# A change to a kernel

A Trainium2 kernel in raw Bass for eight cores. Each change is traced through the code before it is run; then its result is given, and at the end why.

## The inputs

From the reference program:

~~~python
D_MODEL = 1024
BATCH = 8
SEQ = 2048
DEPTH = 1
DEC_BATCH = 128
DEC_SEQ = 8
N_MEM = 256
D_A = 384
D_B = 384
N_XHEADS = 4
XHEAD_DIM = 64
D_X = N_XHEADS * XHEAD_DIM
D_MIX = D_A + D_B + D_X
CONV_A = 3
CONV_B = 31
SPLIT_SIZES = (D_A, D_A, D_A, D_A, D_B, D_B, D_B, D_X, D_X)
D_IN = 4 * D_A + 3 * D_B + 2 * D_X
EPS = 1e-6
def setup_inputs(seed: int = 0) -> dict:
    key = jax.random.key(seed)
    ks = jax.random.split(key, 24)
    f32 = jnp.float32
    nrm = lambda k, shape, s: jax.random.normal(k, shape, f32) * s
    return {
        "x_prompt": nrm(ks[0], (BATCH, SEQ, D_MODEL), 1.0),
        "x_sample": nrm(ks[1], (DEC_BATCH, DEC_SEQ, D_MODEL), 1.0),
        "state_conv_a": nrm(ks[2], (DEPTH, DEC_BATCH, CONV_A - 1, D_A), 1.0),
        "state_conv_b": nrm(ks[3], (DEPTH, DEC_BATCH, CONV_B - 1, D_B), 0.5),
        "cache_mem_k": nrm(ks[4], (DEPTH, DEC_BATCH, N_MEM, N_XHEADS, XHEAD_DIM), 1.0),
        "cache_mem_v": nrm(ks[5], (DEPTH, DEC_BATCH, N_MEM, N_XHEADS, XHEAD_DIM), 1.0),
        "mem_prompt": nrm(ks[6], (BATCH, N_MEM, D_MODEL), 1.0),
        "g_norm": 1.0 + nrm(ks[7], (DEPTH, D_MODEL), 0.02),
        "w_in": nrm(ks[8], (DEPTH, D_MODEL, D_IN), D_MODEL ** -0.5),
        "w_conv_a": nrm(ks[9], (DEPTH, CONV_A, D_A), CONV_A ** -0.5),
        "b_conv_a": nrm(ks[10], (DEPTH, D_A), 0.01),
        "w_conv_b": nrm(ks[11], (DEPTH, CONV_B, D_B), CONV_B ** -0.5),
        "b_conv_b": nrm(ks[12], (DEPTH, D_B), 0.01),
        "ln_g": 1.0 + nrm(ks[13], (DEPTH, D_B), 0.02),
        "ln_b": nrm(ks[14], (DEPTH, D_B), 0.01),
        "w_out": nrm(ks[15], (DEPTH, D_MIX, D_MODEL), D_MIX ** -0.5),
        "g_mem": 1.0 + nrm(ks[16], (DEPTH, D_MODEL), 0.02),
        "w_mem_k": nrm(ks[17], (DEPTH, D_MODEL, D_X), D_MODEL ** -0.5),
        "w_mem_v": nrm(ks[18], (DEPTH, D_MODEL, D_X), D_MODEL ** -0.5),
        "g_final": 1.0 + nrm(ks[19], (D_MODEL,), 0.02),
    }
~~~

## The kernel

This version passes the check below. Parts that the changes do not touch are left out, as marked.

~~~python
import numpy as np
import concourse.bass as bass
import concourse.mybir as mybir
from concourse.bass_utils import run_bass_kernel_spmd
from contextlib import ExitStack
F32 = mybir.dt.float32
BF16 = mybir.dt.bfloat16
AF = mybir.ActivationFunctionType
ALU = mybir.AluOpType
AXX = mybir.AxisListType.X
EPS = 1e-6
NCORES = 8
# ... lines 13 to 24 left out
S = "s"
OUT = [(b, t) for b in (0, 1, 2) for t in range(4)] + [(S, 0)] + [(3, t) for t in range(4)]
NO = {k: i for i, k in enumerate(OUT)}
# ... lines 28 to 60 left out
    def wait_ge(self, sem, n):
        if n > self.seen.get(sem.name, 0):
            self.seen[sem.name] = n
            self.engine.wait_ge(sem, n)
def build_nc():
# ... lines 66 to 84 left out
    yp = dout("yp", (2048, 1024))
    ys = dout("ys", (128, 1024))
# ... lines 87 to 97 left out
    with ExitStack() as es:
# ... lines 99 to 174 left out
        v_xh, v_ht, v_resid, v_norm, v_win, v_mem = sem("x_scaled"), sem("h_copy"), sem("resid"), sem("y_norm"), sem("w_cast_dve"), sem("mem_v")
# ... lines 176 to 185 left out
        d_y = [sem("dma_y%d" % i) for i in range(4)]
# ... lines 187 to 197 left out
        def x_res(k):
            n = NO[k]
            return stg[:, n % 4, :], d_res[n % 4], 16 * (n // 4 + 1)
# ... lines 201 to 215 left out
        def bank_read(k):
# ... lines 217 to 247 left out
            if s == "out":
                return v_resid, 2 * NO[k[1:3]] + k[3] + 1
# ... lines 250 to 279 left out
        def tensor_program(pe):
# ... lines 281 to 357 left out
            def out_proj(b, tiles):
                o = outT_s if b == S else outT
                for grp in (tiles,):
                    banks = {(t, half): free_bank(on, "out", b, t, half) for t in grp for half in range(2)}
                    on.wait_ge(d_wout, 16)
                    for ks in ((0, 1, 6, 7), (2, 3, 4, 5)):
                        for t in grp:
                            for half in range(2):
                                for k in ks:
                                    if b == S:
# ... lines 368 to 458 left out
            for b in range(4):
# ... lines 460 to 471 left out
                if b == 3:
                    out_proj(S, (0,))
# ... lines 474 to 544 left out
        def scalar_program(act):
# ... lines 546 to 626 left out
            def conv_out(b, j):
# ... lines 628 to 637 left out
                if j == 2 and b:
                    on.wait_ge(c_sq2, NO[b - 1, 3] + 1)
# ... lines 640 to 646 left out
            def out_square(b, t):
                n = NO[b, t]
# ... lines 649 to 653 left out
                if b != S:
                    on.wait_ge(*full("lnst", b))
                act.activation(out=yq[2], in_=x_res((b, t))[0], func=AF.Square, accum_out=ss2[:, n % 4:n % 4 + 1]).then_inc(c_sq2, 1)
# ... lines 657 to 721 left out
            for b in range(4):
# ... lines 723 to 728 left out
                if b == 3:
                    out_square(S, 0)
# ... lines 731 to 775 left out
        def vector_program(dve):
# ... lines 777 to 788 left out
            def copy_h(kind, b, t):
# ... lines 790 to 796 left out
                if kind == "s":
                    dst = hT_s[:]
                else:
                    dst = hT[b % 2][:, :, t * 128:(t + 1) * 128]
                    if b >= 2:
                        on.wait_ge(*full("bg", b - 2, 2))
                dve.tensor_tensor(out=dst, in0=src, in1=cst[:, C_GN:C_GN + 8].unsqueeze(2).to_broadcast([128, 8, 128]), op=ALU.mult).then_inc(v_ht, 1)
# ... lines 804 to 904 left out
            def out_norm(b, t):
                n = NO[b, t]
                x = x_res((b, t))[0]
                on.wait_ge(d_gfin, 16)
                on.wait_ge(g_rs2, n + 1)
                for h in LAST_HALVES if (b, t) == (3, 3) else (slice(0, 1024),):
                    dve.scalar_tensor_tensor(out=x[:, h], in0=x[:, h], scalar=rs2[:, n % 4:n % 4 + 1], in1=gfin[:, h], op0=ALU.mult,
                                             op1=ALU.mult).then_inc(v_norm, 1)
            def out_resid(b, t):
                x, s, v = x_res((b, t))
# ... lines 915 to 1001 left out
            for b in range(4):
# ... lines 1003 to 1010 left out
                if b == 3:
                    out_resid(S, 0)
                    out_norm(S, 0)
# ... lines 1014 to 1073 left out
                    copy_h(*nxt[1])
                    scale_x(*nxt[3])
                for jx in range(2):
                    attn_out(b, jx)
                on.wait_ge(g_lnr, b + 1)
                ln_nb(lnt, v_lnnb)
                conv_a(b, 1)
                if g0 is not None:
                    score_max_s(g0 + 1)
                ln_elem(b)
                if nxt:
                    copy_h(*nxt[2])
                for k in nxt[4:]:
                    scale_x(*k)
                if g0 is not None:
                    norm_p_s(g0 + 1)
                out_b(b, 0)
                conv_a(b, 2)
                out_b(b, 1)
                out_b(b, 2)
                for k in nxt[3:]:
                    copy_h(*k)
                if b == 0:
                    glu_s()
                for t in range(4):
                    out_resid(b, t)
                    if t:
                        out_norm(b, t - 1)
                    if g0 is not None and t == 2:
                        turned_p_s(g0 + 1)
                out_norm(b, 3)
                if g0 is not None:
                    mask_o_s(g0 + 1)
                if b == 0:
                    conv_a_s()
        def pool_program(pool):
            on = Waits(pool)
            own = [0]
            def rsqrt(dst, src, mul, n_src, done):
                pool.tensor_scalar(out=dst, in0=src, scalar1=mul, scalar2=EPS, op0=ALU.mult, op1=ALU.add).then_inc(g_self, 1)
                own[0] += 1
                on.wait_ge(g_self, own[0])
                pool.tensor_tensor(out=dst, in0=dst, in1=nhalf[:, 0:n_src], op=ALU.pow).then_inc(done, 1)
            def rsqrt_x(kind, b, t):
                n = NP[kind, b, t]
                on.wait_ge(c_ssq, n + 1)
                if n >= 8:
                    on.wait_ge(v_xh, n - 7)
                rsqrt(rsn[:, n % 8:n % 8 + 1], ssn[:, n % 8:n % 8 + 1], 1.0 / 1024, 1, g_rsn)
            def u_out(b):
                for j in range(3):
                    if b == S:
                        on.wait_ge(v_s, DVE_S["glu"])
                        pool.dma_start(out=uds_v[:, j, :], in_=ubuf_s[:, j, :]).then_inc(d_uw[j], 16)
                    else:
                        on.wait_ge(v_glu, by3(b, j))
                        pool.dma_start(out=ud_v[:, j, 30 + 512 * b:30 + 512 * b + 512], in_=ubuf[:, j, :]).then_inc(d_uw[j], 16)
            def u_in(b):
                n = {0: 1, S: 2, 1: 3, 2: 4, 3: 5}[b]
                if b == S:
                    on.wait_ge(*full("out", 0, 3, 1))
                elif b:
                    on.wait_ge(*full("out", b - 1, 3, 1))
                if b == 1:
                    on.wait_ge(*full("s_conv"))
                for j in range(3):
                    on.wait_ge(d_uw[j], 16 * n)
                    for t in range(4):
                        q = slice(32 * t, 32 * t + 32)
                        if b == S:
                            src = uds[128 * j:128 * j + 128, t:t + 608].rearrange("(g c) w -> c g w", c=32)
                            pool.dma_start(out=u4_s[q, j, :, 0:608], in_=src).then_inc(d_u4[j], 16)
                        else:
                            w = 540 - (t == 3)
                            src = ud[128 * j:128 * j + 128, 512 * b + t:512 * b + t + w].rearrange("(g c) w -> c g w", c=32)
                            pool.dma_start(out=u4[q, j, :, 0:w], in_=src).then_inc(d_u4[j], 16)
            def load_wa(i):
                c = slice(13 + 4 * i, 17 + 4 * i)
                pool.dma_start(out=win[:, c].rearrange("p c k w -> p c (k w)"), in_=w_in[:, c, :], max_dma_last_dim=4096).then_inc(d_wa[i], 16)
            def load_kv(g, part):
# ... lines 1154 to 1175 stand in the diff
            on.wait_ge(g_set, 3)
            pool.memset(u4[96:128, :, :, 539:540], 0.0).then_inc(g_set, 1)
            on.wait_ge(g_set, 4)
            pool.memset(qbd[:], 0.0).then_inc(g_set, 1)
            on.wait_ge(g_set, 5)
            pool.dma_start(out=ud_v[:, :, 0:30], in_=zt[:, :, 0:30]).then_inc(d_zero, 16)
            on.wait_ge(d_cst, 16)
            pool.tensor_tensor(out=w4[:], in0=cst[:, C_E4:C_E4 + 32].unsqueeze(1).to_broadcast([128, 96, 32]),
                               in1=cst[:, C_WC4:C_WC4 + 96].unsqueeze(2).to_broadcast([128, 96, 32]), op=ALU.mult).then_inc(g_w4, 1)
            for t in range(4):
                rsqrt_x("p", 0, t)
            on.wait_ge(d_zero, 16)
            on.wait_ge(*w_loaded(5))
            load_wa(0)
            for b in range(4):
                g0 = GROUP.get(b)
                nxt = NEXT[b]
                u_out(b)
                if b == 0:
                    for k in PREP[4:6]:
                        rsqrt_x(*k)
                    load_wa(1)
                u_in(b)
                if b == 0:
                    load_wa(2)
                if b == 3:
                    out_round(S)
                for k in nxt[:2]:
                    rsqrt_x(*k)
                if b == 0:
                    pool.dma_start(out=wout[:], in_=w_out[:, :, :], max_dma_last_dim=4096).then_inc(d_wout, 16)
                if b == 1:
                    on.wait_ge(v_s, DVE_S["lnvar"])
                    rsqrt(lnt_s[:, :, 2], lnt_s[:, :, 1], 1.0, 1, g_lnrs)
                if g0 is not None:
                    on.wait_ge(*full("s_sc", g0))
                    load_kv(g0 + 1, 0)
                if nxt:
                    rsqrt_x(*nxt[2])
                if g0 is not None:
                    on.wait_ge(*full("s_pv", g0))
                    load_kv(g0 + 1, 1)
                on.wait_ge(v_lnvar, b + 1)
                rsqrt(lnt[:, :, 2], lnt[:, :, 1], 1.0, 4, g_lnr)
                for k in nxt[3:]:
                    rsqrt_x(*k)
                if b == 0:
                    on.wait_ge(d_scb, 16)
                    on.wait_ge(*full("lnst", 0))
                    pool.memset(ubuf_s[:, :, 608:UW], 0.0)
                    pool.tensor_copy(out=ubuf_s[:, :, 0:608].rearrange("p j (s w) -> p j s w", w=38)[:, :, :, 0:30], in_=scbf).then_inc(g_hist, 1)
                    on.wait_ge(g_hist, 1)
                    load_kv(0, 0)
                    load_kv(0, 1)
                    pool.dma_start(out=o_sb_old[:, :, :], in_=scb_rows[:, 8:30, :]).then_inc(d_small[4], 16)
                    u_out(S)
                out_round(b)
                if b == 0:
                    u_in(S)
                if b == 1:
                    on.wait_ge(*full("s_sc", 1))
                    load_kv(2, 0)
                    on.wait_ge(*full("s_pv", 1))
                    load_kv(2, 1)
        def sync_program(sp):
            on = Waits(sp)
            def load_x(kind, b, t):
                k = (kind, b, t)
                n = NP[k]
                x, s, v = x_tile(k)
                if n >= 4:
                    on.wait_ge(v_xh, n - 1 if n >= 6 else n - 3)
                src = {"p": xp, "m": mem, "s": xs}[kind]
                r = b * 512 + t * 128
                sp.dma_start(out=x, in_=src[r:r + 128, :]).then_inc(s, 16)
            def load_w(i):
                kind, c = WSEQ[i]
                if w_before(i) is not None:
                    on.wait_ge(*w_cast(w_before(i)))
                sp.dma_start(out=stg[:, WSLOT[i], :], in_=(w_in if kind == "w" else w_mem)[:, c, :]).then_inc(d_w[WSLOT[i]], 16)
            def load_res(b, t):
                n = NO[b, t]
                x, s, v = x_res((b, t))
                if n < 4:
                    on.wait_ge(*w_cast(12 + n))
                else:
# ... lines 1262 to 1267 stand in the diff
                load_w(i)
            load_x("m", 0, 0)
            load_x("m", 0, 1)
            for i in range(8, 17):
                load_w(i)
            for k in NEXT[0]:
                load_x(*k)
            sp.dma_start(out=cvh_s[:], in_=sca[:, :, :]).then_inc(d_sca, 16)
            sp.dma_start(out=gfin[:], in_=g_final.partition_broadcast(128)).then_inc(d_gfin, 16)
# ... lines 1277 to 1291 stand in the diff
                    on.wait_ge(v_glu, by3(3, 2))
                    sp.dma_start(out=o_pb[:, :, :], in_=u32[:]).then_inc(d_small[1], 16)
            on.wait_ge(v_cgv, by3(3, 2))
            sp.dma_start(out=o_pa[:, :, :], in_=cvh[:]).then_inc(d_small[2], 16)
            for t in range(4):
                n = NO[3, t]
                for i, h in enumerate(LAST_HALVES if t == 3 else (slice(0, 1024),)):
                    on.wait_ge(v_norm, n + 1 + i)
                    sp.dma_start(out=yp[1536 + 128 * t:1664 + 128 * t, h], in_=x_res((3, t))[0][:, h]).then_inc(d_yl[t + i], 16)
            for sl in range(4):
                sp.wait_ge(d_y[sl], 16 * sum(1 for o in OUT if NO[o] % 4 == sl and o[0] != 3))
            for i in range(5):
                sp.wait_ge(d_yl[i], 16)
            for i in range(5):
                sp.wait_ge(d_small[i], 16)
            for i in range(2):
                sp.wait_ge(d_pkv[i], 32)
        block = es.enter_context(nc.Block())
        @block.tensor
        def _(e):
            tensor_program(e)
        @block.scalar
        def _(e):
            scalar_program(e)
        @block.vector
        def _(e):
            vector_program(e)
        @block.gpsimd
        def _(e):
            pool_program(e)
        @block.sync
        def _(e):
            sync_program(e)
    return nc
_NC_CACHE = {}
def chunked(w, order):
    w = w.reshape(8, 128, -1, 128)[:, :, order, :]
    return np.ascontiguousarray(w.transpose(1, 2, 0, 3).reshape(128, len(order), 1024))
def by_channel(a):
    return np.ascontiguousarray(a.reshape(-1, 3, 128).transpose(2, 1, 0))
def kernel(x_prompt, x_sample, state_conv_a, state_conv_b, cache_mem_k, cache_mem_v, mem_prompt,
           g_norm, w_in, w_conv_a, b_conv_a, w_conv_b, b_conv_b, ln_g, ln_b, w_out, g_mem,
           w_mem_k, w_mem_v, g_final):
    f = lambda a: np.ascontiguousarray(np.asarray(a, dtype=np.float32))
    x_prompt, x_sample = f(x_prompt), f(x_sample)
    state_conv_a, state_conv_b = f(state_conv_a), f(state_conv_b)
    cache_mem_k, cache_mem_v, mem_prompt = f(cache_mem_k), f(cache_mem_v), f(mem_prompt)
    if "nc" not in _NC_CACHE:
        _NC_CACHE["nc"] = build_nc()
    nc = _NC_CACHE["nc"]
    cols = np.zeros((128, C_END), np.float32)
    cols[:, C_GN:C_GN + 8] = f(g_norm)[0].reshape(8, 128).T
    cols[:, C_GM:C_GM + 8] = f(g_mem)[0].reshape(8, 128).T
    for c, a in ((C_BCB, b_conv_b), (C_LNG, ln_g), (C_LNB, ln_b), (C_BCA, b_conv_a)):
        cols[:, c:c + 3] = f(a)[0].reshape(3, 128).T
    cols[:, C_WCA:C_WCA + 9] = f(w_conv_a)[0].reshape(3, 3, 128).transpose(2, 1, 0).reshape(128, 9)
    taps = np.zeros((32, 384), np.float32)
    taps[0:31] = f(w_conv_b)[0]
    cols[:, C_WC4:C_WC4 + 96] = taps.reshape(8, 4, 12, 32).transpose(1, 3, 2, 0).reshape(128, 96)
    row = np.arange(128)
    cols[row, C_E4 + row % 32] = 1.0
    cols[row, C_SEL + 8 * (row // 32) + row % 8] = 1.0
    cols[row, C_MASK + row // 8 % 4] = 1.0
    order = [(COL[g] + 128 * j) // 128 for g, j in CHUNKS]
    w_mem = np.concatenate([f(w_mem_k)[0], f(w_mem_v)[0]], axis=1)
    shared = dict(
        w_in=chunked(f(w_in)[0], order), w_mem=chunked(w_mem, [0, 1, 2, 3]),
        w_out=np.ascontiguousarray(f(w_out)[0].reshape(8, 128, 1024).transpose(1, 0, 2)),
        cols=cols, g_final=f(g_final), ident=np.eye(128, dtype=np.float32),
    )
    in_maps = []
    for c in range(NCORES):
        s0, s1 = 16 * c, 16 * (c + 1)
        m = dict(shared)
        m["xp"] = x_prompt[c]
        m["xs"] = np.ascontiguousarray(x_sample[s0:s1].reshape(128, 1024))
        m["mem"] = mem_prompt[c]
        m["sca"] = by_channel(state_conv_a[0, s0:s1])
        m["scb"] = by_channel(state_conv_b[0, s0:s1])
        m["scb_rows"] = np.ascontiguousarray(state_conv_b[0, s0:s1])
# ... lines 1372 to 1379 left out
    y_prompt = np.stack([R[c]["yp"] for c in range(NCORES)], 0)
    y_sample = np.concatenate([R[c]["ys"].reshape(16, 8, 1024) for c in range(NCORES)], 0)
# ... lines 1382 to 1389 left out
~~~

## The check

Each version is built for the chip and then run in the instruction-level simulator with its race detector on. The run must end, and the outputs must be finite and agree with the reference within bounds. A version can fail by a data race, a semaphore race, a deadlock, NaN or inf, wrong values, a read of memory that it has not written, or a refusal by the build. The simulator fills memory that was never written with NaN and refuses most reads of bytes that still belong to an earlier tile. The race detector takes semaphore waits and drains, with what follows from them, as order. Queue order serves between TensorE's matmuls and transposes, except in the row-tile case below; on another engine it does not order a compute instruction's write after an earlier compute instruction's read, whatever the distance. It also counts as data races, when nothing orders them, two engines on one PSUM bank and 32-partition quadrant, reads included; two matmuls from different row tiles of one tiling mode into one bank and quadrant; and two Pool instructions in which different Q7 cores both read or both write the same 16 partitions, the cores being counted from each operand's start partition. A wait on an engine's compute instruction covers its earlier compute instructions. Most reads of SBUF or PSUM bytes last written under another tensor's name are refused, padding included.

## Change 1, to the kernel above

~~~diff
--- before.py
+++ after.py
@@ -1154,22 +1154,12 @@
                 src = (ck, cv)[part]
                 pool.dma_start(out=skv[:, part, :, :], in_=src[:, 4 * g:4 * g + 4, :], max_dma_last_dim=4096).then_inc(d_kv[part], 16)
             def out_round(b):
-                nt = 1 if b == S else 4
-                def store(t):
-                    n = NO[b, t]
-                    on.wait_ge(v_norm, n + 1)
-                    dst = ys[:, :] if b == S else yp[b * 512 + t * 128:b * 512 + (t + 1) * 128, :]
-                    pool.dma_start(out=dst, in_=x_res((b, t))[0]).then_inc(d_y[n % 4], 16)
-                for t in range(nt):
+                for t in range(1 if b == S else 4):
                     n = NO[b, t]
                     on.wait_ge(c_sq2, n + 1)
                     if n >= 4:
                         on.wait_ge(v_norm, n - 3)
                     rsqrt(rs2[:, n % 4:n % 4 + 1], ss2[:, n % 4:n % 4 + 1], 1.0 / 1024, 1, g_rs2)
-                    if t and b != 3:
-                        store(t - 1)
-                if b != 3:
-                    store(nt - 1)
             pool.memset(nhalf[:], -0.5).then_inc(g_set, 1)
             pool.memset(ones[:], 1.0).then_inc(g_set, 1)
             pool.memset(zt[:], 0.0).then_inc(g_set, 1)
@@ -1262,6 +1252,11 @@
                     on.wait_ge(d_y[n % 4], 16 * (n // 4))
                 src = xs[:, :] if b == S else xp[b * 512 + t * 128:b * 512 + (t + 1) * 128, :]
                 sp.dma_start(out=x, in_=src).then_inc(s, 16)
+            def store_y(b, t):
+                n = NO[b, t]
+                on.wait_ge(v_norm, n + 1)
+                dst = ys[:, :] if b == S else yp[b * 512 + t * 128:b * 512 + (t + 1) * 128, :]
+                sp.dma_start(out=dst, in_=x_res((b, t))[0]).then_inc(d_y[n % 4], 16)
             for t in range(4):
                 load_x("p", 0, t)
             for i in range(8):
@@ -1277,15 +1272,20 @@
             on.wait_ge(*full("mkt", 1))
             sp.dma_start(out=scbf.rearrange("p j s w -> p (j s w)"), in_=scb.rearrange("p j w -> p (j w)")).then_inc(d_scb, 16)
             for b in range(4):
+                if b:
+                    for t in range(4):
+                        store_y(b - 1, t)
+                if b == 3:
+                    load_res(S, 0)
                 for t in range(4):
+                    if (b, t) == (3, 3):
+                        store_y(S, 0)
                     load_res(b, t)
                 if b == 0:
                     on.wait_ge(v_s, DVE_S["glu32"])
                     sp.dma_start(out=o_sb_new[:, :, :], in_=us32).then_inc(d_small[3], 16)
                     on.wait_ge(v_s, DVE_S["cgv"])
                     sp.dma_start(out=o_sa[:, :, :], in_=cvh_s[:]).then_inc(d_small[0], 16)
-                if b == 2:
-                    load_res(S, 0)
                 for k in NEXT[b + 1] if b < 3 else []:
                     load_x(*k)
                 if b == 2:
~~~

### Trace

1. The hunks, in order.
 - `out_round`: the nested `store` (wait `v_norm`, Pool DMA from `stg[:, n % 4, :]`, increment `d_y[n % 4]`) is removed. The `c_sq2` wait, the `v_norm, n - 3` wait and `rsqrt` into `rs2` stay.
 - `store_y` in `sync_program`: same wait, destination, source and semaphore, now issued from SP.
 - SP loop: `store_y(b - 1, t)` for four tiles when b > 0; `load_res(S, 0)` moves from b == 2, after the loads, to b == 3, before them; `store_y(S, 0)` is put before `load_res(3, 3)`.

2. Numbering. `OUT` gives (0,t) n=0..3, (1,t) 4..7, (2,t) 8..11, S n=12, (3,t) 13..16. Slots `n % 4`: S is in slot 0, (3,0), (3,1), (3,2) in 1, 2, 3, and (3,3), n=16, in slot 0 again.

3. Is a store legal and ordered on SP? `store_y` waits `v_norm, n + 1`. `out_norm` increments `v_norm` once per tile in `NO` order; only (3,3) has two halves, and it is stored by the tail. For (0,0) the wait is 1, for (1,2), n=6, it is 7, for S it is 13. The vector write of x is therefore complete before the DMA reads it. The copy is fp32 SBUF to fp32 DRAM with no cast, and the Trainium skill gives plain copies to SP. `Waits` drops only waits at or below one already made on the same queue; the order 1..12, 13, then the tail's 14 and up is rising.

4. Is slot reuse guarded? `load_res` with n ≥ 4 waits `d_y[n % 4]` ≥ `16 * (n // 4)`.
 - (1,0), n=4: `d_y[0]` ≥ 16, from store n=0, issued just before.
 - (2,3), n=11: `d_y[3]` ≥ 32, from n=3 and n=7.
 - S, n=12: `d_y[0]` ≥ 48, from n=0, 4, 8; (2,0) is stored at the head of b == 3.
 - (3,0), n=13: `d_y[1]` ≥ 48, from n=1, 5, 9.
 - (3,3), n=16: `d_y[0]` ≥ 64, needing S, which is stored immediately ahead.
 The store-before-load order on one queue is not relied on; the full `d_y` count is what orders the overwrite. The Trainium skill says two DMAs on one queue are not ordered and that the completion semaphore is, which is what this uses.

5. Can two stores share one `d_y` in flight, so that a count is met by the wrong one? Store n+4 needs norm n+4, which needs the residual of n+4, which uses `d_res`, whose load waited for the full `d_y` of store n. One store per semaphore is outstanding at a time. The tail waits are 64 for slot 0 (n=0, 4, 8, 12) and 48 for the others, unchanged and reachable.

6. Does SP block on itself at b = 1 or 2? All four `store_y(b - 1, t)` come before `load_res(b, 0)`. `store_y(0, 3)` waits `v_norm` 4, produced by `out_norm(0, 3)` at the end of vector iteration 0. That norm needs `g_rs2`, Pool's `out_round(0)`, and residual loads (0,t) issued earlier. It needs no tile of b = 1, since those residuals come in the next vector iteration. Formerly `load_res(1, 3)` already waited for the store of (0,3), so the `load_x` calls for `NEXT[b + 1]` are held by the same event as before.

7. The moved `load_res(S, 0)` is the harder case. In b == 2, SP now runs `on.wait_ge(v_glu, by3(3, 2))` before it loads S; formerly S was loaded first. Vector has `out_resid(S, 0)` then `out_norm(S, 0)` at b == 3. If the vector's GLU of b = 3 came after `out_resid(S, 0)`, SP would wait for GLU, vector for S, and neither would move. The vector lines 1003 to 1010 are left out, so the position must follow from printed lines.

8. It does follow. `out_norm(S, 0)` waits `g_rs2` 13, which Pool gives in `out_round(S)`. At b == 3 Pool first runs `u_out(b)`, with `on.wait_ge(v_glu, by3(b, j))` for all three j, and only then `out_round(S)`. Thus in the passing version vector could not finish `out_norm(S, 0)` unless GLU of b = 3 was already issued ahead of it. The residual and the norm are adjacent calls, so that GLU also precedes `out_resid(S, 0)`. Whatever PE and ACT supply to that GLU cannot need the S residual, which is later on vector. The stores of b = 2 feed only `d_y`. The suspected cycle is absent.

9. At (3,3), `store_y(S, 0)` waits `v_norm` 13. That takes S loaded, `out_square(S, 0)`, Pool's `out_round(S)` and the norm. `u_in(3)`, before `out_round(S)`, waits `full("out", 2, 3, 1)`, a PE event of the previous block. S precedes the (3,t) residuals on vector, so (3,3) is not required first.

10. Removed waits on Pool: `v_norm` 4 after block 0, 8 after block 1, 12 after block 2, 13 after S. What did they also cover?
 - `rs2[n % 4]`: overwritten under `v_norm, n - 3`, the norm of n-4, still present. For n=16 it is 13, the norm of S.
 - `ss2`: ACT's square of n+4 needs residual n+4, then `d_y` of n, then norm n, then `g_rs2` n+1; Pool's read is finished by then.
 - `ubuf`: read after `v_glu`. `u4`: written after `full("out", b - 1, 3, 1)`, and for b == 1 also `full("s_conv")`. `u4_s`: after `full("out", 0, 3, 1)`.
 - `ud`: `u_in(0)` reads columns up to 541 (3 + 539 wide), `u_out(1)` writes from 542; disjoint.
 - `skv`: each later load has its own `s_sc` or `s_pv` wait. `lnt` and `lnt_s`: `v_lnvar` and `v_s`. `rsn`: `v_xh, n - 7`.
 No printed Pool access leaned on the removed waits.

11. Could another engine have leaned on them through Pool, for example PE through `d_u4`? `u_in(b)` still follows `u_out(b)`'s `v_glu` wait and the PE waits. Bank reuse goes through `free_bank`, whose body is left out; nothing printed ties it to `d_y` or to Pool's stores.

12. Weighing: slot counts, final totals and queue orders all agree. The riskiest new access is the load of S into slot 0, now behind the `v_glu` wait; the line closing it is Pool's `on.wait_ge(v_glu, by3(b, j))` ahead of `out_round(S)`, with `d_y[0]` ≥ 48 guarding the bytes. What remains is a hidden transitive dependency on Pool's old waits. The forecast is that the version passes.

Verdict before the run: it passes the check (chance of passing: 88 in 100).

### Result

The version passed the check. It also gave the right result on a Trainium2 chip.

## Why change 1 passed

A near version deadlocked:

~~~text
DeadlockException: Deadlock detected!
simulate(): machine quiescent with 5 timeline(s) still parked — deadlock:
  Core 0: SP waits for an instruction of its own.
  Core 0: SP is stuck at I-4705 (EventSemaphore, just before kernel.py:1254): dma_y0 (Sem176) is 32 and must be >= 48. SP I-4710 (DMACopy, kernel.py:1259) would add 16, but comes 5 instructions after this wait, on the same engine; 1 more instruction would add to it.
  Core 0: PL is stuck at I-4564 (EventSemaphore, just before kernel.py:1113): out_square (Sem112) is 12 and must be >= 13. ACT I-3232 (Activation, kernel.py:656) would add 1, but comes 2 instructions after I-3230, where ACT is stuck; 4 more instructions would add to it.
[cut]
~~~

From that version to this one:

~~~diff
--- before.py
+++ after.py
@@ -1276,8 +1276,10 @@
                     for t in range(4):
                         store_y(b - 1, t)
+                if b == 3:
+                    load_res(S, 0)
                 for t in range(4):
+                    if (b, t) == (3, 3):
+                        store_y(S, 0)
                     load_res(b, t)
-                if b == 3:
-                    store_y(S, 0)
                 if b == 0:
                     on.wait_ge(v_s, DVE_S["glu32"])
@@ -1285,6 +1287,4 @@
                     on.wait_ge(v_s, DVE_S["cgv"])
                     sp.dma_start(out=o_sa[:, :, :], in_=cvh_s[:]).then_inc(d_small[0], 16)
-                if b == 2:
-                    load_res(S, 0)
                 for k in NEXT[b + 1] if b < 3 else []:
                     load_x(*k)
~~~

The easiest break is SP waiting for a store that it issues itself. Every y store now sits on SP's in-order queue, and `load_res` waits `d_y[n % 4]` ≥ `16 * (n // 4)`. Tile S is n = 12 in slot 0, so its load needs `d_y[0]` ≥ 48, from the stores of n = 0, 4 and 8. The third, (2,0), is issued by `store_y(b - 1, t)` at the head of b == 3. Putting `load_res(S, 0)` just after those stores keeps the count reachable.

The near version kept that load in `if b == 2:`, ahead of the store. Its message says so: `dma_y0` is 32 and must be ≥ 48, and I-4710 would add 16 "5 instructions after this wait, on the same engine". Pool's wait for `out_square` ≥ 13 follows, because the square of S needs its residual, hence its load.

The same version had a second cycle that its run did not reach (not run): `load_res(3, 3)`, n = 16, waits 64, and the fourth store was `store_y(S, 0)` after the loop. Here it stands under `if (b, t) == (3, 3):`, before that load.

In the starting kernel Pool issued these stores, so SP's waits were met from another queue. The rule, that a queue cannot pass its own wait, rests on the message and the code's order.

The trace in hindsight. The forecast was right. Step 4 decided it: it placed the store of (2,0) before the load of S, and the store of S before the load of (3,3), and counted 48 and 64 correctly. Steps 7 and 8 settled the other possible cycle, through the `v_glu` wait. 

Step 8 inferred the vector order from Pool's printed waits, because the start of vector's b == 3 block is left out. Step 11 left `free_bank` open. The pass shows no deadlock or race from either in the checked run. The right result on the chip is separate evidence for that run only.

To carry over. When stores move onto the queue that also issues the loads waiting for them, list that queue in issue order and check that every store counted by a load's wait stands ahead of that load, including the odd tile that shares a slot.
